# A change to a kernel

A Trainium2 kernel in raw Bass. Each change is traced through the code before it is run; then its result is given, and at the end why.

## The inputs

From the reference program:

~~~python
D_MODEL = 1024
BATCH = 1
SEQ = 512
DEPTH = 1
DEC_BATCH = 1
DEC_SEQ = 64
PAST_LEN = 512
CHUNK = 64
WINDOW = 128
WIN_CHUNKS = WINDOW // CHUNK
ATTN_HEADS = 8
ATTN_KV_HEADS = 2
ATTN_GROUP = ATTN_HEADS // ATTN_KV_HEADS
ATTN_HEAD_DIM = 64
RET_HEADS = 4
RET_KEY_DIM = 128
RET_VALUE_DIM = 256
RET_ROPE_BASE = 10000.0
FFN_HIDDEN = ((8 * D_MODEL + 3 * 256 - 1) // (3 * 256)) * 256
PLE_DIM = 256
NORM_EPS = 1e-6
GN_EPS = 1e-5
IN_SIZES = (ATTN_HEADS * ATTN_HEAD_DIM, ATTN_KV_HEADS * ATTN_HEAD_DIM, ATTN_KV_HEADS * ATTN_HEAD_DIM,
            RET_HEADS * RET_KEY_DIM, RET_HEADS * RET_KEY_DIM, RET_HEADS * RET_VALUE_DIM,
            RET_HEADS * RET_VALUE_DIM, D_MODEL, D_MODEL)
D_IN = sum(IN_SIZES)
kernel_name = 'swa_sink_retention_hybrid_stream_step'
_drawn_inputs = setup_inputs
def setup_inputs(seed: int = 0) -> dict:
    key = jax.random.key(seed)
    ks = jax.random.split(key, 24)
    f32 = jnp.float32
    n_win = min(WINDOW, PAST_LEN)
    def nrm(k, shape, scale):
        return jax.random.normal(k, shape, f32) * scale
    def gain(k):
        return 1.0 + nrm(k, (DEPTH, D_MODEL), 0.01)
    return {
        'x_prompt': nrm(ks[0], (BATCH, SEQ, D_MODEL), 1.0),
        'x_sample': nrm(ks[1], (DEC_BATCH, DEC_SEQ, D_MODEL), 1.0),
        'p_prompt': nrm(ks[2], (DEPTH, BATCH, SEQ, PLE_DIM), 1.0),
        'p_sample': nrm(ks[3], (DEPTH, DEC_BATCH, DEC_SEQ, PLE_DIM), 1.0),
        'cache_attn_k': nrm(ks[4], (DEPTH, DEC_BATCH, n_win, ATTN_KV_HEADS, ATTN_HEAD_DIM), 1.0),
        'cache_attn_v': nrm(ks[5], (DEPTH, DEC_BATCH, n_win, ATTN_KV_HEADS, ATTN_HEAD_DIM), 1.0),
        'state_ret': nrm(ks[6], (DEPTH, DEC_BATCH, RET_HEADS, RET_KEY_DIM, RET_VALUE_DIM), 0.5),
        'g_mix_pre': gain(ks[7]),
        'w_in': nrm(ks[8], (DEPTH, D_MODEL, D_IN), D_MODEL ** -0.5),
        'attn_sinks': nrm(ks[9], (DEPTH, ATTN_HEADS), 1.0),
        'w_branch_attn': nrm(ks[10], (DEPTH, ATTN_HEADS * ATTN_HEAD_DIM, D_MODEL), (ATTN_HEADS * ATTN_HEAD_DIM) ** -0.5),
        'w_branch_ret': nrm(ks[11], (DEPTH, RET_HEADS * RET_VALUE_DIM, D_MODEL), (RET_HEADS * RET_VALUE_DIM) ** -0.5),
        'w_out': nrm(ks[12], (DEPTH, D_MODEL, D_MODEL), D_MODEL ** -0.5),
        'g_mix_post': gain(ks[13]),
        'g_ffn_pre': gain(ks[14]),
        'w_ffn_gate': nrm(ks[15], (DEPTH, D_MODEL, FFN_HIDDEN), D_MODEL ** -0.5),
        'w_ffn_up': nrm(ks[16], (DEPTH, D_MODEL, FFN_HIDDEN), D_MODEL ** -0.5),
        'w_ffn_down': nrm(ks[17], (DEPTH, FFN_HIDDEN, D_MODEL), FFN_HIDDEN ** -0.5),
        'g_ffn_post': gain(ks[18]),
        'w_ple_proj': nrm(ks[19], (DEPTH, PLE_DIM, D_MODEL), PLE_DIM ** -0.5),
        'w_ple_gate': nrm(ks[20], (DEPTH, D_MODEL, D_MODEL), D_MODEL ** -0.5),
    }
def setup_inputs(seed=0):
    import zlib
    import numpy as np
    out = dict(_drawn_inputs(seed))
    spreads = {}
    factors = {'g_mix_pre': 3.462,
     'attn_sinks': 8.0,
     'g_mix_post': 6.909,
     'g_ffn_pre': 7.156,
     'g_ffn_post': 8.0}
    for name, (base, spread) in spreads.items():
        noise = np.random.default_rng([zlib.crc32(name.encode()), seed]).standard_normal(out[name].shape)
        drawn = base * np.exp(spread * noise) if base else spread * noise
        out[name] = __import__('jax').numpy.asarray(drawn.astype(out[name].dtype))
    for name, factor in factors.items():
        out[name] = (out[name] * factor).astype(out[name].dtype)
    return out
~~~

## The kernel

This version passes the check below. Parts that the changes do not touch are left out, as marked.

~~~python
from contextlib import ExitStack
import numpy as np
import concourse.bass as bass
from concourse import mybir
F32 = mybir.dt.float32
F32R = mybir.dt.float32r
ALU = mybir.AluOpType
ACT = mybir.ActivationFunctionType
P = 128
D = 1024
SEQ, DEC = 512, 64
ROWS = SEQ + DEC
# ... lines 13 to 17 left out
GROUP = HEADS // KV
# ... lines 19 to 54 left out
T_ALL = T_ROT + 2 * ROWS
MASKED = -1.0e30
def tables():
    t = np.zeros((P, T_ALL), np.float32)
    t[:, T_ID:T_ID + P] = np.eye(P)
    m = np.arange(P, dtype=np.float64)
    for h in range(RH):
        lg = np.log1p(-np.exp2(-5.0 - h))
        diff = m[None, :] - m[:, None]
        t[:, T_DEC + h * P:T_DEC + (h + 1) * P] = np.where(
            diff >= 0, np.exp(lg * np.maximum(diff, 0)), 0.0) * RK ** -0.5
        t[:, T_QD + h * P:T_QD + (h + 1) * P] = np.exp(lg * (m + 1))[None, :]
        t[:, T_KD + h] = np.exp(lg * (P - 1 - m)) * RK ** -0.5
        t[:, T_KDS + h] = np.where(m < DEC, np.exp(lg * np.maximum(DEC - 1 - m, 0)), 0.0) * RK ** -0.5
        t[:, T_GL + h] = np.exp(lg * P)
        t[:, T_GLS + h] = np.exp(lg * DEC)
    k = np.arange(KW)[None, :]
    late = np.arange(P)[:, None] >= 64
    own = np.where(late, k >= 64, k < 192)
    t[:, T_MASK:T_MASK + KW] = np.where(own & (k >= P), 0.0, MASKED)
    t[:, T_MASK + KW:T_MASK + 2 * KW] = np.where(own, 0.0, MASKED)
    t[:, T_MASK + 2 * KW:T_MASK + 3 * KW] = np.where(k < P + DEC, 0.0, MASKED)
    half = RK // 2
    inv = (1.0 / (np.float32(10000.0) ** np.linspace(0.0, 1.0, half, dtype=np.float32))).astype(np.float32)
    ang = (np.arange(ROWS, dtype=np.float32)[None, :] * inv[:, None]).astype(np.float32)
    cos, sin = np.cos(ang.astype(np.float64)), np.sin(ang.astype(np.float64))
    t[:, T_ROT:T_ROT + ROWS] = np.concatenate([cos, cos])
    t[:, T_ROT + ROWS:T_ALL] = np.concatenate([-sin, sin])
    return t
def unit(base, step=0, i=0):
    return base // 2 + (step // 2) * i, base % 2
def span(start, size):
    return slice(start, start + size) if isinstance(start, int) else bass.ds(start, size)
def wait(eng, sem, value):
    if not (isinstance(value, int) and value <= 0):
        eng.wait_ge(sem, value)
PLACES = [
    [("att", "A", 0), ("ret", "A", 0)],
    [("att", "N", 0)],
    [("ret", "B", 0), ("ret", "A", 1), ("ret", "N", 0)],
    [("att", "B", 0), ("ret", "C", 0)],
    [("att", "C", 0), ("ret", "B", 1), ("ret", "A", 2), ("ret", "N", 1)],
    [("ret", "C", 1), ("att", "A", 1)],
    [("ret", "B", 2), ("ret", "A", 3), ("ret", "N", 2)],
    [("ret", "C", 2), ("att", "N", 1)],
    [("att", "B", 1), ("ret", "B", 3), ("ret", "A", 4), ("ret", "N", 3)],
    [("ret", "C", 3), ("att", "C", 1)],
    [("ret", "B", 4), ("ret", "N", 4), ("v", None, 0)],
    [("ret", "C", 4), ("v", None, 1)],
]
BRANCH_TILES = (0, 5, 10, GROUP + KD)
def earlier_use(c):
    return 1 if c == 0 else 2
def block_size(b):
    if isinstance(b, int) and b == 0:
        return P, P, KW, {1: P}
    if isinstance(b, int) and b == RH:
# ... lines 112 to 118 stand in the diff
PLE_FIRST = 6
FFN_BANK = {(0, 0): 0, (1, 0): 1, (2, 0): 2, (3, 0): 3, (0, 1): 4, (1, 1): 5, (2, 1): 0, (3, 1): 1,
            (4, 0): 2, (4, 1): 3, (5, 0): 4, (5, 1): 5}
PA0, PS1, PS2, PA1, PS4, PS3, PB1 = range(PRODUCTS)
def group_of(i):
    return next(g for g, tiles in enumerate(GROUPS) if i in tiles)
def down_tiles(n):
    return len(GROUPS[n // KD])
def event_order():
    def both(kind, cs):
        return [(kind, c, h) for c in cs for h in range(2)]
    def split(kind, cs):
        return [(kind, c, h) for h in range(2) for c in cs]
    order = both("out", range(4)) + split("out", range(4, KD)) + both("ple", range(PLE_FIRST))
    order += [("ffn", n, 0) for n in range(4)] + both("ple", range(PLE_FIRST, KD))
    order += [("ffn", n, 1) for n in range(4)] + both("ffn", range(4, 2 * PLAIN))
    for g, tiles in enumerate(GROUPS):
        order += [("prod", i, t) for i in tiles if i >= PLAIN for t in range(PRODUCTS)]
        c0 = KD * g
        order += both("down", range(c0, c0 + KD)) if g < 2 else \
            both("down", range(c0, c0 + 4)) + split("down", range(c0 + 4, c0 + KD))
    return order + split("gate", range(4)) + both("gate", range(4, KD - 1)) + [("gate", KD - 1, 1), ("gate", KD - 1, 0)]
def use_order():
    order = [("out", c) for c in range(KD)] + [("ffn", n) for n in range(2 * PLAIN)]
    for g, tiles in enumerate(GROUPS):
        order += [("prod", i, t) for i in tiles if i >= PLAIN for t in range(PRODUCTS)]
        order += [("down", KD * g + c) for c in range(KD)]
    return order + [("gate", c) for c in range(KD)]
EVENTS = event_order()
EVENT = {e: n + 1 for n, e in enumerate(EVENTS)}
def last_event(u):
    return EVENT[u] if u[0] == "prod" else EVENT[u + (1,)]
def weight_places():
    quarter, made, freed = {}, {}, {}
    reader = [0] * 8
    q = 0
    for n, u in enumerate(use_order()):
        made[u] = U_OUT + n + 1
        if u[0] == "gate":
            if u[1] >= 4:
                before = ("down", 2 * KD + u[1])
                quarter[u], freed[u] = quarter[before], last_event(before)
            continue
        size = 1 if u[0] == "prod" else 2
        q += q % size
        quarter[u] = q % 8
        freed[u] = max(reader[(q + i) % 8] for i in range(size))
        for i in range(size):
            reader[(q + i) % 8] = last_event(u)
        q += size
    return quarter, made, freed
QUARTER, MADE, FREED = weight_places()
def raw_places():
    place, count, freed = {}, {}, {}
    used = [U_OUT - 1, U_OUT, 0, 0]
    loads = [U_OUT // 2, U_OUT // 2, 0, 0]
    r = 0
    for u in use_order():
        if u[0] == "prod" and u[2] > 1 or u[0] == "gate" and u[1] >= 4:
# ... lines 178 to 181 left out
        used[s] = MADE[("prod", u[1], PRODUCTS - 1)] if u[0] == "prod" else MADE[u]
# ... lines 183 to 185 left out
def bank_turns():
# ... lines 187 to 189 left out
    for e in EVENTS:
        if e[0] == "prod":
            b = e[2]
        else:
# ... lines 194 to 197 left out
            if e[0] == "ffn":
# ... lines 199 to 212 left out
S_STEP = {PS1: 0, PS2: 1, PS4: 2, PS3: 3}
def encoder_layer(nc, x_p, x_s, p_p, p_s, cache_k, cache_v, state_in, g_mix_pre, w_in, sinks_in,
                  w_ba, w_br, w_out, g_mix_post, g_ffn_pre, w_fg, w_fu, w_fd, g_ffn_post, w_pp, w_pg,
                  table_in, scratch, y_p, y_s, k_p, v_p, r_p, k_s, v_s, r_s):
    with ExitStack() as ctx:
        base = (nc.sbuf_base + 63) // 64 * 64
        cursor = [base]
        def place(name, shape, dt=F32, at=None):
            size = int(np.prod(shape[1:])) * 4
# ... lines 222 to 305 left out
        yh = place("yh", [P, KD, ROWS], F32R, at=c_at)
        ml = place("ml", [P, KD, ROWS], F32R, at=e_at)
        yl = place("yl", [P, KD, ROWS], F32R, at=d_at)
# ... lines 309 to 316 left out
        t_low_part = place("t_low_part", [P, 2, KD // 2, HALF], at=fh_at + PLAIN * ROWS * 4)
        t_high_part = place("t_high_part", [P, 2, KD // 2, HALF], at=fl_at + PLAIN * ROWS * 4)
# ... lines 319 to 401 left out
        t_ready, t_hi, t_lo, s_ready = sem("t_ready"), sem("t_hi"), sem("t_lo"), sem("s_ready")
        gate_ready, u3_ready, f_ready, f_hi, f_lo = (
            sem("gate_ready"), sem("u3_ready"), sem("f_ready"), sem("f_hi"), sem("f_lo"))
# ... lines 405 to 452 left out
        def _(sp):
# ... lines 454 to 518 left out
            for n in range(2 * PLAIN):
                load_two(("ffn", n), (wfg_v, wfu_v)[n % 2], P * (n // 2))
            for g, tiles in enumerate(GROUPS):
                for i in tiles:
                    if i >= PLAIN:
                        load_two(("prod", i, 0), wfg_v, P * i)
                        load_two(("prod", i, 1), wfu_v, P * i)
# ... lines 526 to 548 left out
        def _(pe):
# ... lines 550 to 773 left out
            def weight(u, k):
# ... lines 775 to 778 left out
                hi, lo = (whi, wlo) if s < 2 else (whi2, wlo2)
                return hi[:, s % 2, at:at + P], lo[:, s % 2, at:at + P]
# ... lines 781 to 785 left out
            def open_bank(e):
# ... lines 787 to 789 left out
                elif b == PB1:
# ... lines 791 to 796 left out
            def half_unit(kind, c, h, x_h, x_l, ks=KD, ready=None, hooks={}):
                e = (kind, c, h)
                pe.wait_ge(lo_ready, MADE[(kind, c)])
                open_bank(e)
                for k in range(ks):
                    if ready is not None:
                        ready(k)
                    ins = triple(e, weight((kind, c), k), x_h[:, k, cols(h)], x_l[:, k, cols(h)], k == 0, k == ks - 1)
                    if k == ks - 1:
                        done(ins, e)
                    if k in hooks:
                        hooks[k]()
# ... lines 809 to 812 left out
                    for c, h in jobs:
                        e = (kind, c, h)
                        if k == 0:
                            pe.wait_ge(lo_ready, MADE[(kind, c)])
                            open_bank(e)
                        ins = triple(e, weight((kind, c), k), x_h[:, k, cols(h)], x_l[:, k, cols(h)], k == 0, k == ks - 1)
                        if k == ks - 1:
                            done(ins, e)
                    if k in hooks:
                        hooks[k]()
            def half_sums_of(h, ready):
                pe.wait_ge(*ready)
                for i in range(HT):
                    at = h * HALF + i * HP
                    ins = nc.tensor.matmul(side[h][0:HP, HALF + i:HALF + i + 1], sqacc[:, at:at + HP], ones[:, 0:1],
                                           start=True, stop=True)
                ins.then_inc(half_sums[h], 1)
            def half_factor(h, n):
                pe.wait_ge(half_rstd[h], n + 1)
                for i in range(HT):
                    ins = nc.tensor.matmul(side[h][:, i * HP:(i + 1) * HP],
                                           rstd[0:HP, HT * h + i:HT * h + i + 1].to_broadcast([HP, P]),
                                           ident[0:HP, 0:HP], start=True, stop=True)
                ins.then_inc(half_bcast[h], 1)
            several("out", ((0, 0), (0, 1)), yh, ml, ready=lambda k: pe.wait_ge(m_lo, k + 1))
            for c in range(1, 4):
                for h in range(2):
                    half_unit("out", c, h, yh, ml)
            for c in range(4, KD):
                half_unit("out", c, 0, yh, ml)
            pe.wait_ge(ret_gated, 5 * RH + CREDIT)
            pe.wait_ge(ret_norm, 5 * RH + CREDIT)
            pe.wait_ge(ret_state, 5 * RH + CREDIT)
            half_unit("out", 4, 1, yh, ml, hooks={4: lambda: half_sums_of(0, (sq_added, 10))})
            half_unit("out", 5, 1, yh, ml, hooks={1: lambda: half_factor(0, 0)})
            half_unit("out", 6, 1, yh, ml)
            half_unit("out", 7, 1, yh, ml)
            pe.wait_ge(ple_lo, KP)
            pe.wait_ge(pl_ready, KP)
            behind = {(1, 1): lambda: half_sums_of(0, (sqr_added, 7)), (2, 1): lambda: half_sums_of(1, (sq_added, 14)),
                      (3, 0): lambda: half_factor(0, 1), (4, 1): lambda: half_factor(1, 0),
                      (6, 0): lambda: half_factor(1, 1)}
            def ple_units(cs):
                for c in cs:
                    for h in range(2):
                        e = ("ple", c, h)
                        open_bank(e)
                        for k in range(KP):
                            at = slice(c * P, (c + 1) * P)
                            ins = triple(e, (whi_p[:, k, at], wlo_p[:, k, at]), ph[:, k, cols(h)], pl[:, k, cols(h)],
                                         k == 0, k == KP - 1)
                        done(ins, e)
                        if (c, h) in behind:
                            behind[(c, h)]()
            ple_units(range(PLE_FIRST))
            several("ffn", [(n, 0) for n in range(4)], yh, yl, ready=lambda k: pe.wait_ge(y_lo, k + 1),
                    hooks={6: lambda: half_sums_of(1, (sqr_added, 14))})
# ... lines 870 to 878 stand in the diff
                       PS4: (yh[:, upper, r1], yl[:, upper, r1]), PS1: (th[:, 0], tl[:, 0]),
                       PS2: (th[:, 1], tl[:, 1]), PS3: (th[:, 2], tl[:, 2]), PB1: (th[:, 3], tl[:, 3])}
            def product(i, t):
                e = ("prod", i, t)
                pe.wait_ge(lo_ready, MADE[e])
                if i == PLAIN and t in (PS1, PS2, PS3, PB1):
                    pe.wait_ge(t_lo, (PS1, PS2, PS3, PB1).index(t) + 1)
                open_bank(e)
                x_h, x_l = factors[t]
                for k in range(KD // 2):
# ... lines 889 to 895 stand in the diff
                        for t in range(PRODUCTS):
                            product(i, t)
                c0, ks = KD * g, len(tiles)
                several("down", ((c0, 0), (c0, 1)), fh, fl, ks, ready=lambda k: f_wait(tiles[k]))
                for c in range(c0 + 1, c0 + (KD if g < 2 else 4)):
                    for h in range(2):
                        half_unit("down", c, h, fh, fl, ks)
            for c in range(c0 + 4, c0 + KD):
                half_unit("down", c, 0, fh, fl, ks)
            half_unit("down", c0 + 4, 1, fh, fl, ks, hooks={4: lambda: half_sums_of(0, (sq_added, 24))})
            half_unit("down", c0 + 5, 1, fh, fl, ks, hooks={1: lambda: half_factor(0, 2)})
            half_unit("down", c0 + 6, 1, fh, fl, ks)
            half_unit("down", c0 + 7, 1, fh, fl, ks)
            def y_transposes(n):
                pe.wait_ge(y_ready, n + 1)
                wait(pe, y_rows, n - 1)
                for i in range(HT):
                    ins = nc.tensor.transpose(side[n % 2][0:HP, i * P:(i + 1) * P],
                                              yt[:, n % 2, i * HP:(i + 1) * HP], ident)
                ins.then_inc(y_t, 1)
            several("gate", ((0, 0), (1, 0)), yh, yl, ready=lambda k: pe.wait_ge(y_lo, 2 * KD + k + 1),
                    hooks={5: lambda: half_sums_of(1, (sq_added, 28))})
            several("gate", ((2, 0), (3, 0)), yh, yl, hooks={0: lambda: half_factor(1, 2)})
            several("gate", ((0, 1), (1, 1)), yh, yl, ready=lambda k: pe.wait_ge(y_lo, 3 * KD + k + 1))
            several("gate", ((2, 1), (3, 1)), yh, yl, hooks={1: lambda: y_transposes(0), 3: lambda: y_transposes(1),
                                                             5: lambda: y_transposes(2), 7: lambda: y_transposes(3)})
            half_unit("gate", 4, 0, yh, yl, hooks={1: lambda: y_transposes(4), 4: lambda: y_transposes(5)})
            half_unit("gate", 4, 1, yh, yl, hooks={1: lambda: y_transposes(6), 3: lambda: y_transposes(7),
                                                   5: lambda: y_transposes(8)})
            for n in range(10, 2 * KD):
                half_unit(*Y_ORDER[n], yh, yl, hooks={4: lambda: y_transposes(n - 1)})
            y_transposes(2 * KD - 1)
            assert seen[0] == len(EVENTS)
        @block.scalar
        def _(act):
            def split_hi(vs, n=KD * P):
                v, s = vs
                act.wait_ge(loaded[s], 32 * (v + 1))
                wait(act, unit_done, 2 * v + s - 1)
                nc.scalar.activation(whi[:, s, 0:n], raw[:, s, 0:n], ACT.Copy).then_inc(hi_ready, 1)
            def settled():
                act.sem_inc(act_passed, 1)
            act.dma_start(ident, table_in[:, T_ID:T_ID + P]).then_inc(ident_in, 16)
            act.dma_start(g_row[0:KD, :], g_mix_pre[0].rearrange("(k p) -> k p", p=P)).then_inc(gain_in, 16)
            for s_ in (state_p_out, state_s_out):
                act.sem_inc(s_, 16 * CREDIT)
            def row_squares(r):
                size = P if r < RT - 1 else DEC
                for q in range(QUARTERS):
                    act.wait_ge(x_in[q], 32)
                wait(act, squares_ready, r)
                nc.scalar.activation(square[0:size, :], x_row[0:size, r, :], ACT.Square,
                                     accum_out=rowsum[0:size, r:r + 1]).then_inc(squares_ready, 1)
            act.wait_ge(init_done, 1)
            nc.scalar.activation(preload[:, :], zeros[:, 0:1], ACT.Copy)
            act.wait_ge(gain_ready, 1)
            for k in range(KD):
# ... lines 953 to 1074 left out
            def merged(c):
                act.wait_ge(m_ready, c + 1)
                settled()
                nc.scalar.activation(yh[:, span(c, 1), :].rearrange("p a n -> p (a n)"), ta[:, :], ACT.Copy).then_inc(m_hi, 1)
# ... lines 1079 to 1092 left out
            def gate_operand(c):
                if c < 2:
                    act.wait_ge(lo_ready, MADE[("prod", FT - 1, PB1)])
                elif c < 4:
                    act.wait_ge(f_lo, PLAIN + FT)
# ... lines 1098 to 1102 left out
            def hi(u):
                if u in (("out", 0), ("out", 1)):
                    act.wait_ge(unit_done, U_OUT - 1 + u[1])
                elif u in (("out", 2), ("out", 3)):
                    act.wait_ge(unit_done, U_OUT)
                elif FREED[u] > 0:
                    act.wait_ge(pe_done, FREED[u])
                q = QUARTER[u]
                dst = hi_of(q)
                if u[0] != "prod":
                    n = (down_tiles(u[1]) if u[0] == "down" else KD) * P
                    act.wait_ge(loaded[RAW[u]], LOADS[u])
                    nc.scalar.activation(dst[:, 0:n], raw_of(RAW[u])[:, 0:n], ACT.Copy).then_inc(hi_ready, 1)
                elif u[2] in (PA0, PA1, PB1):
                    part = ("prod", u[1], 1 if u[2] == PB1 else 0)
                    act.wait_ge(loaded[RAW[part]], LOADS[part])
                    at = 0 if u[2] == PA0 else QUART
                    nc.scalar.activation(dst[:, 0:QUART], raw_of(RAW[part])[:, at:at + QUART], ACT.Copy).then_inc(hi_ready, 1)
                else:
                    act.wait_ge(s_ready, 4 * (u[1] - PLAIN) + S_STEP[u[2]] + 1)
                    nc.scalar.activation(dst[:, 0:QUART], s_sum[:, S_STEP[u[2]], :], ACT.Copy).then_inc(hi_ready, 1)
            hi(("out", 0))
            hi(("out", 1))
            merged(7)
            hi(("out", 2))
            hi(("out", 3))
# ... lines 1129 to 1139 left out
            for c in range(4):
                out_tile(c, 0)
                out_tile(c, 1)
                hi(("out", c + 4))
                if c == 1:
                    act.wait_ge(ple_in, 32)
                    for k in range(KP):
                        nc.scalar.activation(whi_p[:, k, :], raw_p[:, k, :], ACT.Copy).then_inc(ple_hi, 1)
            for c in range(4, KD):
                out_tile(c, 0)
            def res_square(k, h):
                n = KD * h + k
                act.wait_ge(res_ready, n + 1)
                if n >= 3:
                    act.wait_ge(sqr_added, (KD - 1) * ((n - 3) // KD) + max((n - 3) % KD, 1))
                nc.scalar.activation(sq_res[:, n % 3, :], res[:, k, cols(h)], ACT.Square).then_inc(sqr_ready, 1)
            def y_high(k, h, src, n, ready):
                act.wait_ge(ready, n + 1)
                nc.scalar.activation(yh[:, k, cols(h)], src[:, k, cols(h)], ACT.Copy).then_inc(y_hi, 1)
            def ple_tile(c, h):
                e = ("ple", c, h)
                act.wait_ge(pe_done, EVENT[e])
                nc.scalar.activation(proj[:, c, cols(h)], bank_of(e), ACT.Copy).then_inc(bank_read[BANK[e]], 1)
            out_tile(4, 1)
            hi(("ffn", 0))
            res_square(0, 0)
            res_square(1, 0)
            out_tile(5, 1)
            hi(("ffn", 1))
            for k in range(2, 5):
                res_square(k, 0)
            out_tile(6, 1)
            hi(("ffn", 2))
            for k in range(5, KD):
                res_square(k, 0)
            out_tile(7, 1)
            hi(("ffn", 3))
            for n in range(7):
                ple_tile(n // 2, n % 2)
            for k in range(5):
                y_high(k, 0, wide, k, yn_ready)
                ple_tile((k + 7) // 2, (k + 7) % 2)
            for k in range(5, KD):
                y_high(k, 0, wide, k, yn_ready)
            nc.scalar.activation(sq_out[:, 0, 0:1], ones[:, 0:1], ACT.Silu)
            for k in range(KD):
                res_square(k, 1)
            def gate_silu(i, h):
                e = ("ffn", 2 * i, h)
                act.wait_ge(pe_done, EVENT[e])
                if i > 0:
                    before = ("ffn", 2 * i - 1, h)
                    act.wait_ge(bank_read[BANK[before]], TURN[before] + 1)
                nc.scalar.activation(tb[:, cols(h)], bank_of(e), ACT.Silu).then_inc(bank_read[BANK[e]], 1)
            def f_half(i, h):
                e = ("ffn", 2 * i + 1, h)
# ... lines 1196 to 1202 stand in the diff
                ple_tile(n // 2, n % 2)
            for k in range(6):
                y_high(k, 1, wide, KD + k, yn_ready)
            f_half(0, 0)
            for k in range(6, KD):
# ... lines 1208 to 1233 stand in the diff
            def f_high(i):
                act.wait_ge(f_ready, i - PLAIN + 1)
                nc.scalar.activation(fh[:, i - GROUPS[group_of(i)][0], :], ta[:, :], ACT.Copy).then_inc(f_hi, 1)
            def product_out(i, t, first, last):
                e = ("prod", i, t)
                if t == PA0:
                    copy_out(e, kept[:, 0, :])
                if t == PA0 and not first:
                    f_high(i - 1)
                if not last:
                    hi(("prod", i + 1, t))
                elif t in (1, 3, 5, 6):
                    hi(("down", KD * group_of(i) + (1, 3, 5, 6).index(t)))
                if t == PS3:
                    for p in (PA1, PS4):
                        gate = ("prod", i, p)
                        act.wait_ge(bank_read[BANK[gate]], TURN[gate] + 1)
                    nc.scalar.activation(tb[:, :], zt[:, 1, :], ACT.Silu).then_inc(gate_ready, 1)
            for g, tiles in enumerate(GROUPS):
                pairs = [i for i in tiles if i >= PLAIN]
                for i in pairs:
                    for t in range(PRODUCTS):
                        product_out(i, t, i == pairs[0], i == pairs[-1])
                f_high(pairs[-1])
                c0 = KD * g
                if g == 0:
                    act.wait_ge(res_parked, 32)
                if g < 2:
                    for c in range(KD):
                        for h in range(2):
                            e = ("down", c0 + c, h)
                            if g == 0:
                                copy_out(e, wd[:, c, cols(h)])
                        if c < 4:
                            hi(("down", c0 + c + 4))
                        else:
                            first_products(tiles[-1] + 1, c - 4)
            def down_square(c, h):
                e = ("down", 2 * KD + c, h)
                act.wait_ge(bank_read[BANK[e]], TURN[e] + 1)
                if c == 0:
                    dst = sqacc[:, cols(h)]
                else:
                    n = SQUARES.index((c, h))
                    act.wait_ge(sq_added, len(SQUARES) + max(n - 1, 0))
                    dst = sq_out[:, n % 2, :]
                nc.scalar.activation(dst, wd[:, c, cols(h)], ACT.Square).then_inc(sq_ready, 1)
            for c in range(4):
                down_square(c, 0)
                down_square(c, 1)
                hi(("down", 2 * KD + c + 4))
            gate_operand(0)
            for c in range(4, KD):
                down_square(c, 0)
                if c == 4:
                    gate_operand(1)
# ... lines 1290 to 1334 left out
        def _(dve):
# ... lines 1336 to 1531 left out
            def branch_parts(tiles):
                for k in tiles:
                    dst, hi, src = (al[:, k, :], ah[:, k, :], o_att[:, k, :]) if k < GROUP else \
                        (rl[:, k - GROUP, :], rh[:, k - GROUP, :], o_ret[:, k - GROUP, :])
                    dve.wait_ge(branch_hi, k + 1)
                    nc.vector.tensor_tensor(dst, src, hi.bitcast(F32), ALU.subtract).then_inc(branch_lo, 1)
# ... lines 1538 to 1560 left out
            def merged_lo(c):
                dve.wait_ge(m_hi, c + 1)
                dst = ml[:, span(c, 1), :].rearrange("p a n -> p (a n)")
                hi = yh[:, span(c, 1), :].bitcast(F32).rearrange("p a n -> p (a n)")
                nc.vector.tensor_tensor(dst, ta[:, :], hi, ALU.subtract).then_inc(m_lo, 1)
# ... lines 1566 to 1597 left out
            def lo(u):
                dve.wait_ge(hi_ready, MADE[u])
                q = QUARTER[u]
                dst, high = lo_of(q), hi_of(q).bitcast(F32)
                if u[0] != "prod":
                    n = (down_tiles(u[1]) if u[0] == "down" else KD) * P
                    src = raw_of(RAW[u])
                else:
                    n = QUART
                    if u[2] in (PA0, PA1):
                        src = raw_of(RAW[("prod", u[1], 0)])[:, (0 if u[2] == PA0 else QUART):]
                    elif u[2] == PB1:
                        src = raw_of(RAW[("prod", u[1], 1)])[:, QUART:]
                    else:
                        src = s_sum[:, S_STEP[u[2]], :]
                nc.vector.tensor_tensor(dst[:, 0:n], src[:, 0:n], high[:, 0:n], ALU.subtract).then_inc(lo_ready, 1)
            for c in range(2, 4):
                lo(("out", c))
# ... lines 1616 to 1621 left out
            for c in range(4):
# ... lines 1623 to 1630 left out
                lo(("out", c + 4))
# ... lines 1632 to 1653 left out
            def y_low(k, h, src, m):
                dve.wait_ge(y_hi, 2 * KD * m + KD * h + k + 1)
                nc.vector.tensor_tensor(yl[:, k, cols(h)], src[:, k, cols(h)], yh[:, k, cols(h)].bitcast(F32),
# ... lines 1657 to 1678 left out
            residual(KD - 1, 0, wide, res, KD, 0, res_ready)
            for k in range(5, KD):
                add_res_square(k, 0)
            lo(("ffn", 0))
            lo(("ffn", 1))
            half_var_of(0, 1)
            add_square(7, 1)
            lo(("ffn", 2))
            half_var_of(1, 0)
            lo(("ffn", 3))
            for k in range(KD):
                normed(k, 0)
                if k > 0:
                    y_low(k - 1, 0, wide, 0)
            y_low(KD - 1, 0, wide, 0)
            for k in range(KD):
                scale(k, 1, wide, 0)
                if k > 0:
                    residual(k - 1, 1, wide, res, KD, 0, res_ready)
                if k > 3:
                    add_res_square(k - 3, 1)
            residual(KD - 1, 1, wide, res, KD, 0, res_ready)
            for k in range(5, KD):
                add_res_square(k, 1)
            half_var_of(1, 1)
            def f_half(i, h, n):
                gate, up_ = ("ffn", 2 * i, h), ("ffn", 2 * i + 1, h)
                dve.wait_ge(bank_read[BANK[gate]], TURN[gate] + 1)
                dve.wait_ge(pe_done, EVENT[up_])
                wait(dve, f_lo, (0, 1, 0, 3, 2, 4)[n])
                nc.vector.tensor_tensor(ta[:, cols(h)], bank_of(up_), tb[:, cols(h)], ALU.mult).then_inc(bank_read[BANK[up_]], 1)
            def f_half_low(i, h, n):
                dve.wait_ge(f_hi, n + 1)
                nc.vector.tensor_tensor(fl[:, i, cols(h)], ta[:, cols(h)], fh[:, i, cols(h)].bitcast(F32),
                                        ALU.subtract).then_inc(f_lo, 1)
            def t_sum(t):
                lower, upper = slice(0, KD // 2), slice(KD // 2, KD)
                if t in (1, 3):
                    dve.wait_ge(t_ready, t)
                    nc.vector.scalar_tensor_tensor(t_full(t), t_full(t // 2), -1.0, wide[:, upper, cols((1 - t // 2) % 2)],
                                                   ALU.mult, ALU.subtract).then_inc(t_ready, 1)
                else:
                    first, second = ((0, 0), (1, 1))[t // 2], (0, 1)
                    nc.vector.tensor_tensor(t_full(t), wide[:, upper if first[0] else lower, cols(first[1])],
                                            wide[:, lower, cols(1)], ALU.subtract).then_inc(t_ready, 1)
            def t_low(t):
                dve.wait_ge(t_hi, t + 1)
                dve.wait_ge(proj_parked, 16 * KD)
                nc.vector.tensor_tensor(tl[:, t], t_full(t), th[:, t].bitcast(F32), ALU.subtract).then_inc(t_lo, 1)
            for k in range(KD):
                normed(k, 1)
                if k > 0:
                    y_low(k - 1, 1, wide, 0)
                if k == 4:
                    f_half(0, 0, 0)
            y_low(KD - 1, 1, wide, 0)
# ... lines 1735 to 1752 stand in the diff
                    dve.wait_ge(loaded[RAW[part]], LOADS[part])
                a0, a1 = raw_of(RAW[a])[:, 0:QUART], raw_of(RAW[a])[:, QUART:2 * QUART]
                b0, b1 = raw_of(RAW[b])[:, 0:QUART], raw_of(RAW[b])[:, QUART:2 * QUART]
                s1, s2 = s_sum[:, S_STEP[PS1], :], s_sum[:, S_STEP[PS2], :]
                first, second = {PS1: (b0, b1), PS2: (s1, a0), PS4: (s2, a1), PS3: (a0, b0)}[t]
                if t in (PS2, PS4):
                    dve.wait_ge(s_ready, 4 * (i - PLAIN) + S_STEP[t])
                nc.vector.tensor_tensor(s_sum[:, S_STEP[t], :], first, second, ALU.add).then_inc(s_ready, 1)
            def product_operand(i, t):
                if t == PA0:
                    sum_of(i, PS1)
                elif t == PS1:
                    sum_of(i, PS2)
                elif t == PS2:
                    sum_of(i, PS4)
                elif t == PA1:
                    sum_of(i, PS3)
                lo(("prod", i, t))
# ... lines 1771 to 1786 stand in the diff
                nc.vector.tensor_tensor(fl[:, n, :], ta[:, :], fh[:, n, :].bitcast(F32), ALU.subtract).then_inc(f_lo, 1)
            def u_sums(i):
                p1, p5, p6 = (("prod", i, t) for t in (PA0, PS1, PS2))
                n = i - PLAIN
                dve.wait_ge(bank_read[BANK[p1]], TURN[p1] + 1)
                dve.wait_ge(pe_done, EVENT[p6])
                nc.vector.tensor_tensor(kept[:, 2, :], bank_of(p6), kept[:, 0, :], ALU.add).then_inc(bank_read[BANK[p6]], 1)
                dve.wait_ge(bank_read[BANK[p6]], TURN[p6] + 1)
                nc.vector.tensor_tensor(kept[:, 1, :], bank_of(p5), kept[:, 2, :], ALU.add).then_inc(bank_read[BANK[p5]], 1)
            def gate_sum(i):
                p5, p2, p3 = (("prod", i, t) for t in (PS1, PA1, PS4))
                dve.wait_ge(bank_read[BANK[p5]], TURN[p5] + 1)
                dve.wait_ge(pe_done, EVENT[p3])
                nc.vector.tensor_tensor(zt[:, 1, cols(0)], bank_of(p2), kept[:, 0, :], ALU.add).then_inc(bank_read[BANK[p2]], 1)
                nc.vector.tensor_tensor(zt[:, 1, cols(1)], bank_of(p3), kept[:, 1, :], ALU.add).then_inc(bank_read[BANK[p3]], 1)
            def up_late(i):
                p7 = ("prod", i, PS3)
                dve.wait_ge(pe_done, EVENT[p7])
                nc.vector.tensor_tensor(kept[:, 3, :], bank_of(p7), kept[:, 2, :], ALU.add).then_inc(u3_ready, 1)
                nc.vector.tensor_tensor(up[:, cols(1)], bank_of(p7), kept[:, 1, :], ALU.add).then_inc(bank_read[BANK[p7]], 1)
            def f_out(i):
                n = i - PLAIN
                p4, p7 = ("prod", i, PB1), ("prod", i, PS3)
                dve.wait_ge(pe_done, EVENT[p4])
                dve.wait_ge(u3_ready, n + 1)
                nc.vector.tensor_tensor(up[:, cols(0)], bank_of(p4), kept[:, 3, :], ALU.add).then_inc(bank_read[BANK[p4]], 1)
                dve.wait_ge(bank_read[BANK[p4]], TURN[p4] + 1)
                dve.wait_ge(gate_ready, n + 1)
                dve.wait_ge(f_lo, PLAIN + i)
                nc.vector.scalar_tensor_tensor(ta[:, :], up[:, :], -1.0, tb[:, :], ALU.mult, ALU.mult).then_inc(f_ready, 1)
            def product_out(i, t, first, last):
                if t == PS2:
                    u_sums(i)
                elif t == PS4:
                    gate_sum(i)
                elif t == PS3:
                    up_late(i)
                elif t == PB1:
                    f_out(i)
                if not last:
                    product_operand(i + 1, t)
                elif t in (1, 3, 5, 6):
                    lo(("down", KD * group_of(i) + (1, 3, 5, 6).index(t)))
                if t == PA0 and not first:
                    f_low(i - 1)
            for g, tiles in enumerate(GROUPS):
                pairs = [i for i in tiles if i >= PLAIN]
                for i in pairs:
                    for t in range(PRODUCTS):
                        product_out(i, t, i == pairs[0], i == pairs[-1])
                f_low(pairs[-1])
                c0 = KD * g
                if g < 2:
                    for c in range(KD):
                        for h in range(2):
                            e = ("down", c0 + c, h)
# ... lines 1843 to 1846 left out
                        if c < 4:
                            lo(("down", c0 + c + 4))
                        else:
                            first_products(tiles[-1] + 1, c - 4)
# ... lines 1851 to 1860 left out
            for c in range(4):
# ... lines 1862 to 1865 left out
                lo(("down", 2 * KD + c + 4))
# ... lines 1867 to 1916 left out
        def _(pool):
# ... lines 1918 to 2040 left out
            pool.wait_ge(pe_done, EVENT[("prod", FT - 1, PRODUCTS - 1)])
# ... lines 2042 to 2070 left out
~~~

## The check

Each version is built for the chip and then run in the instruction-level simulator with its race detector on. The run must end, and the outputs must be finite and agree with the reference within bounds. A version can fail by a data race, a semaphore race, a deadlock, NaN or inf, wrong values, a read of memory that it has not written, or a refusal by the build. The simulator fills memory that was never written with NaN and refuses most reads of bytes that still belong to an earlier tile.

## Change 1, to the kernel above

~~~diff
--- before.py
+++ after.py
@@ -112,7 +112,7 @@
         return DEC, 0, P + DEC, {0: P, 1: DEC}
     return P, 0, KW, {0: P, 1: P}
 GROUPS = (range(0, 8), range(8, 15), range(15, 22))
-PLAIN = 3
+PLAIN = 2
 QUART = KD // 2 * P
 HT, HP = 3, HALF // 3
 PRODUCTS = 7
@@ -870,9 +870,6 @@
             ple_units(range(PLE_FIRST, KD))
             several("ffn", ((0, 1), (1, 1)), yh, yl, ready=lambda k: pe.wait_ge(y_lo, KD + k + 1))
             several("ffn", ((2, 1), (3, 1)), yh, yl)
-            for n in (4, 5):
-                for h in range(2):
-                    half_unit("ffn", n, h, yh, yl)
             lower, upper = slice(0, KD // 2), slice(KD // 2, KD)
             r0, r1 = cols(0), cols(1)
             factors = {PA0: (yh[:, lower, r0], yl[:, lower, r0]), PA1: (yh[:, upper, r0], yl[:, upper, r0]),
@@ -889,7 +886,7 @@
                     ins = triple(e, weight(e, k), x_h[:, k, :], x_l[:, k, :], k == 0, k == KD // 2 - 1)
                 done(ins, e)
             def f_wait(i):
-                pe.wait_ge(f_lo, (3, 4, 6)[i] if i < PLAIN else PLAIN + i + 1)
+                pe.wait_ge(f_lo, (3, 4)[i] if i < PLAIN else PLAIN + i + 1)
             for g, tiles in enumerate(GROUPS):
                 for i in tiles:
                     if i >= PLAIN:
@@ -1196,7 +1193,7 @@
                 act.wait_ge(bank_read[BANK[e]], TURN[e] + 1)
                 nc.scalar.activation(fh[:, i, cols(h)], ta[:, cols(h)], ACT.Copy).then_inc(f_hi, 1)
             def t_high(t):
-                act.wait_ge(t_ready, 4)
+                act.wait_ge(t_ready, t + 1)
                 nc.scalar.activation(th[:, t], t_full(t), ACT.Copy).then_inc(t_hi, 1)
             gate_silu(0, 0)
             for n in range(2 * PLE_FIRST, 2 * KD):
@@ -1208,26 +1205,24 @@
                 y_high(k, 1, wide, KD + k, yn_ready)
             gate_silu(1, 0)
             f_half(1, 0)
-            hi(("ffn", 4))
-            hi(("ffn", 5))
-            gate_silu(0, 1)
-            f_half(0, 1)
-            t_high(0)
-            t_high(1)
-            gate_silu(1, 1)
-            f_half(1, 1)
-            t_high(2)
-            t_high(3)
             def first_products(i, n):
                 for t in ((PA0, PS1), (PS2, PA1), (PS4, PS3), (PB1,))[n]:
                     hi(("prod", i, t))
-            for n in range(3):
-                first_products(PLAIN, n)
-            gate_silu(2, 0)
-            gate_silu(2, 1)
-            first_products(PLAIN, 3)
-            f_half(2, 0)
-            f_half(2, 1)
+            t_high(0)
+            hi(("prod", PLAIN, PA0))
+            t_high(1)
+            hi(("prod", PLAIN, PS1))
+            gate_silu(0, 1)
+            f_half(0, 1)
+            hi(("prod", PLAIN, PS2))
+            hi(("prod", PLAIN, PA1))
+            hi(("prod", PLAIN, PS4))
+            gate_silu(1, 1)
+            t_high(2)
+            f_half(1, 1)
+            hi(("prod", PLAIN, PS3))
+            t_high(3)
+            hi(("prod", PLAIN, PB1))
             def copy_out(e, dst):
                 act.wait_ge(pe_done, EVENT[e])
                 nc.scalar.activation(dst, bank_of(e), ACT.Copy).then_inc(bank_read[BANK[e]], 1)
@@ -1735,18 +1730,6 @@
             f_half_low(0, 0, 0)
             f_half(1, 0, 1)
             f_half_low(1, 0, 1)
-            t_sum(0)
-            t_sum(1)
-            lo(("ffn", 4))
-            t_sum(2)
-            t_sum(3)
-            lo(("ffn", 5))
-            f_half(0, 1, 2)
-            f_half_low(0, 1, 2)
-            t_low(0)
-            t_low(1)
-            f_half(1, 1, 3)
-            f_half_low(1, 1, 3)
             def sum_of(i, t):
                 a, b = (("prod", i, n) for n in range(2))
                 for part in (a, b):
@@ -1771,16 +1754,25 @@
             def first_products(i, n):
                 for t in ((PA0, PS1), (PS2, PA1), (PS4, PS3), (PB1,))[n]:
                     product_operand(i, t)
-            first_products(PLAIN, 0)
-            first_products(PLAIN, 1)
-            f_half(2, 0, 4)
-            f_half(2, 1, 5)
+            t_sum(0)
+            t_sum(1)
+            product_operand(PLAIN, PA0)
+            t_low(0)
+            product_operand(PLAIN, PS1)
+            f_half(0, 1, 2)
+            f_half_low(0, 1, 2)
+            t_low(1)
+            product_operand(PLAIN, PS2)
+            t_sum(2)
+            product_operand(PLAIN, PA1)
+            t_sum(3)
+            product_operand(PLAIN, PS4)
+            f_half(1, 1, 3)
+            f_half_low(1, 1, 3)
             t_low(2)
-            first_products(PLAIN, 2)
+            product_operand(PLAIN, PS3)
             t_low(3)
-            first_products(PLAIN, 3)
-            f_half_low(2, 0, 4)
-            f_half_low(2, 1, 5)
+            product_operand(PLAIN, PB1)
             def f_low(i):
                 dve.wait_ge(f_hi, PLAIN + i + 1)
                 n = i - GROUPS[group_of(i)][0]
~~~

### Trace

1. Hunks in diff order.
   - `PLAIN` goes from 3 to 2. This moves `t_low_part`, `t_high_part`, the unit, event and quarter lists, and the `f_lo`/`f_hi` counts.
   - PE drops ffn units 4 and 5, and `f_wait` takes `(3, 4)`.
   - `t_high(t)` waits `t_ready >= t + 1` instead of 4.
   - ACT order: `t_high`, product `hi`, silu and `f_half` are interleaved. This touches `th`, `tb`, `fh`, `whi`.
   - DVE order: the t_sum/lo/f_half block is removed, then interleaved with `product_operand`. This touches `t_full`, `tl`, `s_sum`, `ta`, `fl`, `wlo`.

2. Do the counts fit `PLAIN = 2`? `f_half_low` runs (0,0), (1,0), (0,1), (1,1), so `f_lo` reaches 4. Tile 0 is complete at 3 and tile 1 at 4, matching `(3, 4)`. Tile 2's `f_low` makes 5, equal to `PLAIN + i + 1`; the last, tile 21, gives 24. `f_out(2)` waits `PLAIN + i` = 4. ACT `f_half` uses the same order, so `f_hi` n+1 matches, and `f_low(2)` waits 5. `f_half` reads entries n = 0..3 of its tuple: 0, 1, 0, 3. For n = 3, the third `f_half_low` has finished reading `ta[:, cols(1)]`. The counts agree.

3. Do the moved parts overlap `fh` or `fl` rows in use? The offset is 2·576·4 = 4608 bytes, and the size is 2·4·288·4 = 9216, ending at 13824 of 18432. Plain tiles write rows 0 and 1, up to byte 4608. `fh[:, 2]` is first written by `f_high(2)`, behind `f_ready`, behind PB1 of tile 2, which waits `t_lo` 4. No overlap is live.

4. Weight slots: out takes 16 quarters and four ffn units take 8, so tile 2's products start at quarter 0. PA0/PS1 are freed by ffn 0, PS2/PA1 by ffn 1, PS4/PS3 by ffn 2, PB1 by ffn 3. Six tiles take 42 quarters, 24 to 66, which is even, so the down pairs are aligned. Later, 82 + 49 = 131 is bumped to 132. The slots hold.

5. Is there a cycle? Trip by trip:
   - DVE does `t_sum(0)`, `t_sum(1)`, then sum PS1, then `lo(PA0)`. ACT reaches `hi(PA0)` after `t_high(0)`, which needs only `t_ready` 1.
   - ACT `hi(PS1)` needs `s_ready` 1, already given. ACT `f_half(0,1)` needs DVE `f_half(0,1,2)`, which sits behind `t_low(0)` (`t_hi` 1) and `lo(PS1)`.
   - `hi(PS2)` needs `s_ready` 2 from `product_operand(PS1)`; `hi(PS4)` needs 3 from `product_operand(PS2)`.
   - `gate_silu(1,1)` needs PE's ffn (2,1) and DVE's earlier `f_half(0,1,2)`. PE runs (2,1) in bank 0 after `gate_silu(0,0)`, so nothing circular.
   - `t_high(2)` needs `t_ready` 3, issued before `product_operand(PA1)`; `t_high(3)` needs 4, issued before PS4.

   No cycle appears in the printed waits. Both engines keep product order PA0 to PB1, as `MADE` requires.

6. Product banks: PA0 bank 0 follows ffn (2,1), PS1 bank 1 follows (3,1), PS2 and PA1 follow (2,0) and (3,0), PS4 and PS3 follow (0,1) and (1,1). Each previous result has an ACT or DVE reader before it. The lines of `open_bank` are partly left out; the listed readers all still exist.

7. Is the weakened `t_high` wait enough? For read-after-write it is: increments of `t_ready` come only from DVE's `t_sum`, in order, so t+1 means `t_full(t)` is written. The old value 4 for every t, though, also held the write of `th` behind every read made by `t_sum(2)` and `t_sum(3)`. Those read `wide[:, upper, cols(1)]`, `wide[:, lower, cols(1)]` and `wide[:, upper, cols(0)]`. The question is whether `th` shares bytes with `wide`; its `place` line is left out.

8. Space bears on that. Each [P, 8, 576] fp32 buffer takes 18432 bytes. Live together around `t_high` are `wide`, `yh`, `yl`, `res` (until `res_parked`), `proj` (until `proj_parked`), `fh` and `fl`: 129024 bytes. Weight hi and lo are 8·2048·2 = 32768, and raw is 4·4096 = 16384, total 178176. `th` is [P, 4, 4, 288], another 18432, total 196608. Then `kept` 4608, `ta` and `tb` 4608, `zt` at least 4608, `up` 2304, `s_sum` 8192: 24320 more, total 220928. The Trainium skill's SBUF page gives about 208 KiB usable, 212992 bytes. The set does not fit apart, so some of it shares bytes.

9. What can `th` share? Not `fh`/`fl` rows: 9216 bytes of each hold `t_full`. Not `proj` without a wait: `t_low` carries `dve.wait_ge(proj_parked, 16 * KD)` for `tl`, and `t_high` has none. Not `res`: ACT waits for `res_parked` only before the `wd` copies. `yh` and `yl` are product factors. `wide` has exactly the size of `th`, its last printed reader before the products is `t_sum(3)`, and a wait of 4 is precisely what such sharing needs. If instead `s_sum` shared `wide`, its new early write between `t_sum(1)` and `t_sum(2)` would hit the same live reads.

10. The new order against that sharing: ACT issues `t_high(0)` at `t_ready` 1 and `t_high(1)` at 2. DVE issues `t_sum(2)` only after `t_low(1)` and `lo(PS2)`, and `t_sum(3)` after `lo(PA1)`. So `th[:, 0]` and `th[:, 1]` are written while `wide` still has two reads to come. `t_sum(1)` may even be reading `wide` and `t_full(0)` while `t_high(0)` runs, since `t_ready` 1 says nothing about it. No semaphore orders that pair: the ACT write and the DVE read are free against each other.

11. Remaining places: `tb` is reused by the product silu after ACT `f_half(1,1)`, itself behind the DVE reader. `t_low` stays behind `t_hi` and `proj_parked`. Both close.

12. Weighing: counts, banks, slots and waits agree. The lost ordering of `th` writes against `wide` reads is the fault, inferred from the space total and the old wait, with the placement line unseen. The unordered `t_high(0)` against `t_sum(1)` would be met before any wrong output. The forecast is a data race; wrong values would follow behind it.

Verdict before the run: it fails with a data race (chance of passing: 22 in 100).

### Result

The version read memory that it had not written, or went out of bounds.

~~~text
RuntimeError: Attempt to read data for sbuf tensor wide_117 (id: 74) accessed memory that's potentially conflicting with
  - th_132 (line 226, 
~~~

## Trying a fix

Step 10 found it: `wide_117` is read after `th_132` has claimed shared bytes; the message is cut after line 226. A repair must put all four `t_sum` calls before any `t_high`. Restoring count 4 alone would deadlock at `lo(PA0)`, so DVE's sums move too.

~~~diff
--- before.py
+++ after.py
@@ -1194,5 +1194,5 @@
                 nc.scalar.activation(fh[:, i, cols(h)], ta[:, cols(h)], ACT.Copy).then_inc(f_hi, 1)
             def t_high(t):
-                act.wait_ge(t_ready, t + 1)
+                act.wait_ge(t_ready, 4)
                 nc.scalar.activation(th[:, t], t_full(t), ACT.Copy).then_inc(t_hi, 1)
             gate_silu(0, 0)
@@ -1757,4 +1757,6 @@
             t_sum(0)
             t_sum(1)
+            t_sum(2)
+            t_sum(3)
             product_operand(PLAIN, PA0)
             t_low(0)
@@ -1764,7 +1766,5 @@
             t_low(1)
             product_operand(PLAIN, PS2)
-            t_sum(2)
             product_operand(PLAIN, PA1)
-            t_sum(3)
             product_operand(PLAIN, PS4)
             f_half(1, 1, 3)
~~~

Every read of `wide` by `t_sum` now precedes the fourth `t_ready` increment, and every write of `th` follows it. The sums wait only for their own earlier increments, so `t_low(0)` can still be reached. They also precede the first `s_sum` write. `PLAIN = 2` and the rest of the interleaving stay. The remaining risk lies in left-out placements, raw-slot reuse or bank waits that counted on three plain tiles; the printed counts agree, so a pass is likely. Chance of passing: 82 in 100.

The patched version passed the check.

The pass confirms that `wide` is no longer read after `th` claims its bytes, and that the rest of the change holds with it in the simulator; the patched version was not run on a chip. It cures the fault, giving up the lowered waits of `t_high(0)`, `t_high(1)` and `t_high(2)` and the spreading of the sums. "A repair must put all four `t_sum` calls before any `t_high`" says more than is shown: the offsets are not printed.

## Why change 1 failed

The rule comes from the check's description: most reads of bytes that still belong to an earlier tile are refused, and it makes no exception for a read that a wait orders. Before the change, the count of 4 in `t_high` kept each write of `th` behind every read of `wide` by the sums; the four sums stood before any `t_low`, and ACT's `hi(("ffn", 4))`, for which the `lo(("ffn", 4))` between the sums waits, stood before `t_high(0)`, so the count could be reached.

Which `t_sum` was refused is not shown. If the two tiles begin at the same byte, `th[:, 0]` and `th[:, 1]` cover `wide[:, lower]`, which `t_sum(2)` is the next to read.

A chip would be harmed where the bytes of the early `th` parts fall in the halves still to be read: the late sums would take `th` values.

The trace in hindsight. Steps 7 to 10 reached the true cause. Step 12 went wrong in the class. It ranked the unordered pair `t_high(0)` and `t_sum(1)` first and forecast a race. Step 10 had already placed `t_sum(2)` after `t_low(1)`, and `t_sum(3)` later still: `t_low(0)` and `t_low(1)` wait on `t_hi`, so those two reads follow the writes of `th[:, 0]` and `th[:, 1]` on every schedule. An ordered read of another tensor's bytes is no race; the stated check refuses it. The order was certain and printed; the shared bytes were inferred. Steps 10 and 12 also did not ask whether `t_high(0)` and `t_sum(1)` meet at all: `t_sum(1)` reads `t_full(0)` and the upper half of `wide`, and `th[:, 0]` is the first quarter of `th`, so tiles that begin at the same byte give that pair nothing in common. Both only read `t_full(0)`. The trace also missed the pair that would race under that placement: `t_high(2)` waits only for `t_ready` 3, so no wait orders it against `t_sum(3)`, and `th[:, 2]` would cover the first two rows of `wide[:, upper]`, which `t_sum(3)` reads. `t_sum(2)` comes before `t_sum(3)` on the same engine, so its refused read would still come before that of `t_sum(3)`.

Step 8's total takes all the names it lists as live together. It shows at most that some sharing is needed, not which; the pairing with `wide` in step 9 was inference, which the message bore out. Step 6 says itself that the lines of `open_bank` are partly left out, so step 12's claim that the banks agree said more than had been shown. The patched version keeps those counts and banks and passes.

To carry over. When a wait on a count is lowered and the producers are spread out, check whether the old count also kept a buffer laid over the producers' input from being written too early; if a later wait then orders the read after that write, expect a refused read rather than a race.
